# A change to a kernel

A Trainium2 kernel in raw Bass. Each change is traced through the code before it is run; then its result is given, and at the end why.

## The inputs

From the reference program:

~~~python
D_MODEL = 1024
BATCH = 1
SEQ = 512
DEPTH = 2
MEM_LEN = 256
NORM_EPS = 1e-6
RWKV_HEADS = 8
RWKV_HEAD_DIM = 64
RWKV_WIDTH = RWKV_HEADS * RWKV_HEAD_DIM
DECAY_LORA = 64
ICLR_LORA = 64
GATE_LORA = 128
RWKV_IN = 3 * RWKV_WIDTH + 2 * DECAY_LORA + 2 * ICLR_LORA + GATE_LORA
RWKV_SPLITS = [RWKV_WIDTH, 2 * RWKV_WIDTH, 3 * RWKV_WIDTH,
               3 * RWKV_WIDTH + 2 * DECAY_LORA,
               3 * RWKV_WIDTH + 2 * DECAY_LORA + 2 * ICLR_LORA]
SGU_WIDTH = D_MODEL // 2
SGU_GROUPS = 4
SGU_GROUP_DIM = SGU_WIDTH // SGU_GROUPS
SGU_CHUNK = 128
AB_IN = RWKV_IN + 2 * SGU_WIDTH
AB_OUT = RWKV_WIDTH + SGU_WIDTH
DIFF_HEADS = 8
DIFF_HEAD_DIM = 64
DIFF_V_DIM = 2 * DIFF_HEAD_DIM
DIFF_QK_WIDTH = DIFF_HEADS * 2 * DIFF_HEAD_DIM
DIFF_V_WIDTH = DIFF_HEADS * DIFF_V_DIM
DIFF_IN = 2 * DIFF_QK_WIDTH + DIFF_V_WIDTH
Q_BLOCK = 128
CROSS_HEADS = 4
CROSS_HEAD_DIM = D_MODEL // CROSS_HEADS
D_FF = 2816
CONV_WIDTH = 3
N_EVEN = (DEPTH + 1) // 2
N_ODD = DEPTH // 2
~~~

The reference program's inputs, by name, type and shape:

~~~text
x: float32 [1, 512, 1024]
mem: float32 [1, 256, 1024]
mem_norm: float32 [1024]
mix_norm: float32 [2, 1024]
cross_norm: float32 [2, 1024]
ffn_norm: float32 [2, 1024]
ab_w_in: float32 [1, 1024, 2944]
ab_shift_prev: float32 [1, 1920]
ab_shift_next: float32 [1, 1920]
rwkv_w0: float32 [1, 2, 512]
rwkv_w2: float32 [1, 2, 64, 512]
rwkv_a0: float32 [1, 2, 512]
rwkv_a2: float32 [1, 2, 64, 512]
rwkv_g2: float32 [1, 128, 512]
rwkv_k_k: float32 [1, 512]
rwkv_k_a: float32 [1, 512]
rwkv_r_k: float32 [1, 8, 64]
rwkv_out_gain: float32 [1, 8, 64]
sgu_v_gain: float32 [1, 512]
sgu_w_s: float32 [1, 4, 128, 128]
sgu_b: float32 [1, 4, 128]
ab_w_out: float32 [1, 1024, 1024]
diff_w_in: float32 [1, 1024, 3072]
diff_q_gain: float32 [1, 64]
diff_k_gain: float32 [1, 64]
diff_lambda_q1: float32 [1, 64]
diff_lambda_k1: float32 [1, 64]
diff_lambda_q2: float32 [1, 64]
diff_lambda_k2: float32 [1, 64]
diff_out_gain: float32 [1, 128]
diff_w_out: float32 [1, 1024, 1024]
cross_wq: float32 [2, 1024, 1024]
cross_wkv: float32 [2, 1024, 2048]
cross_q_gain: float32 [2, 256]
cross_k_gain: float32 [2, 256]
cross_wo: float32 [2, 1024, 1024]
ffn_w_up: float32 [2, 1024, 5632]
ffn_conv_w: float32 [2, 3, 5632]
ffn_conv_b: float32 [2, 5632]
ffn_w_down: float32 [2, 2816, 1024]
~~~

## The kernel

This version passes the check below. Parts that the changes do not touch are left out, as marked.

~~~python
import math
import concourse.bass as bass
from concourse import mybir
F32 = mybir.dt.float32
F32R = mybir.dt.float32r
ALU = mybir.AluOpType
ACT = mybir.ActivationFunctionType
AX = mybir.AxisListType
P = 128
D = 1024
DC = D // P
SEQ = 512
# ... lines 13 to 19 left out
NJ = RW // P
CH = 64
NCH = SEQ // CH
# ... lines 23 to 31 left out
VEC_TILES = [
    [("mix_norm", 16), ("ffn_conv_b", 88), ("cross_q_gain", 4), ("cross_k_gain", 4)],
    [("cross_norm", 16), ("ffn_norm", 16), ("mem_norm", 8), ("ab_shift_prev", 15),
     ("ab_shift_next", 15), ("rwkv_w0", 8), ("rwkv_a0", 8), ("rwkv_k_k", 4), ("rwkv_k_a", 4),
     ("rwkv_r_k", 4), ("rwkv_out_gain", 4), ("sgu_v_gain", 4), ("diff_out_gain", 1),
# ... lines 37 to 47 left out
RK = {m: (i * CH, CH) for i, m in enumerate(MASKS)}
RK["bones"] = (len(MASKS) * CH, P)
RK["reset"] = (len(MASKS) * CH + P, SEQ)
RK["ident2"] = (len(MASKS) * CH + P + SEQ, HD)
RK_W = len(MASKS) * CH + P + SEQ + HD
class Tally:
    def __init__(self, sem):
        self.sem, self.n = sem, 0
    def sig(self, instruction, by=1):
        instruction.then_inc(self.sem, by)
        self.n += by
        return self.n
def build(nc, a, out):
    sems = {}
    def S(name):
        if name not in sems:
            sems[name] = nc.alloc_semaphore(name)
        return sems[name]
# ... lines 66 to 72 left out
    def at(tag, x, n):
        s, b = base[tag, x]
        return s, b + n
    low = (nc.sbuf_base + 31) // 32 * 32
    def sb(name, shape, at, dt=F32):
# ... lines 78 to 87 left out
    SM = sb("SM", [P, 256], 117760)
# ... lines 89 to 99 left out
    ZS = [sb(f"ZS{c}", [P, SEQ], r2 + 2048 * c) for c in range(15)]
    KK = sb("KK", [P, NJ, SEQ], r2 + 30720)
    r3 = r2 + 38912
    names5 = ["GBR", "GKA", "GKR", "AI", "UU"]
    U5 = {n: sb(n, [P, 2, 8, CH], r3 + 4096 * i) for i, n in enumerate(names5)}
    GBR, GKA, GKR, AI, UU = (U5[n] for n in names5)
    TT = sb("TT", [P, 2, 8, CH], r3 + 20480)
    XX = sb("XX", [P, 2, 8, CH], r3 + 24576)
# ... lines 108 to 111 left out
    SQN = [sb(f"SQN{j}", [P, SEQ], r3 + 18432 + 2048 * j) for j in range(NJ)]
# ... lines 113 to 115 left out
    TMP = [sb(f"TMP{i}", [P, 2, SEQ], 4096 * i) for i in range(4)]
    AR = [sb(f"AR{i}", [P, 2, 2, SEQ], w0 + 16384 * i) for i in range(2)]
    BET = sb("BET", [P, 2, SEQ], w0 + 8192)
# ... lines 119 to 161 left out
    PS = nc.alloc_psum_tensor("PS", [P, 8, BANK], F32)
    def col(name, i=0, n=1):
        c = COL[name] + i
        return COLS[:, c:c + n]
    def rk(name, p0=0, p1=P):
        o, w = RK[name]
        return RC[p0:p1, o:o + w]
# ... lines 169 to 173 left out
    def gemm(name, w, groups, k0, k1, nb, late=False):
# ... lines 175 to 180 left out
        for gi, k in order:
# ... lines 182 to 190 left out
            else:
                used_at[i] = ("done", before + n)
        banks = sum(widths)
        gemms[name] = g_list
        shares(name, "g", done=banks, wused=use.get(name, 0), ev=banks)
# ... lines 196 to 200 left out
    gemm("zu", a["ab_w_in"][0], [[(1920, 512)]], 0, DC, 4)
# ... lines 202 to 204 left out
    def plan_tail(l):
        gemm(f"kk{l}", a["cross_wkv"][l], halves, 0, DC, MT)
# ... lines 207 to 219 left out
    class Engine:
# ... lines 221 to 225 left out
        def mine(self, instruction):
            self.own.sig(instruction)
        def wait_mine(self):
            self.e.wait_ge(self.own.sem, self.own.n)
# ... lines 230 to 254 left out
    def split_lo(V, upto):
        while V.split < min(upto, len(plan)):
            i = V.split
            V.e.wait_ge(S("w_hi"), i + 1)
            V.e.tensor_tensor(part(WLO[i % 3], i), part(WRAW[i % 2], i), part(WHI[i % 3], i).bitcast(F32),
                              ALU.subtract).then_inc(S("w_lo"), 1)
            V.split += 1
    def gemm_pe(T, name, hi, lo, tokens_out=True, nt=SEQ, operand=None, beside=None):
        e = T.e
        for i, gi, si in sorted((i, gi, si) for gi, g in enumerate(gemms[name]) for si, (i, _, _) in enumerate(g[0])):
# ... lines 265 to 272 left out
            for b in range(nb):
# ... lines 274 to 277 left out
                for kk in range(nk):
                    k = kb + kk
                    for q, (wt, ht) in enumerate(((WHI, hi), (WHI, lo), (WLO, hi))):
                        w = wt[i % 3]
                        if tokens_out:
                            l, r = ht(k)[:, b * P:b * P + P], w[:, kk, 0:width]
                        else:
                            l, r = w[:, kk, b * P:b * P + P], ht(k)[:, 0:nt]
                        mm = e.matmul(o, l, r, start=(si == 0 and kk == 0 and q == 0),
                                      stop=(si == len(steps) - 1 and kk == nk - 1 and q == 2))
                if si == len(steps) - 1:
                    mm.then_inc(sem(name, "done"), 1)
            if si < len(steps) - 1:
                mm.then_inc(sem(name, "wused"), 1)
    def gemm_side(E, name, split, evac, limit=None, beside=None):
        s = 0
        for gi, (steps, nb, banks) in enumerate(gemms[name]):
# ... lines 295 to 299 left out
            if evac is not None:
                for b in range(nb):
                    E.e.wait_ge(*at(name, "done", banks + b + 1))
# ... lines 303 to 305 left out
    banks_before, before = {}, {0: None, 4: None}
# ... lines 307 to 330 left out
    def norm_dve_front(V, tag, src, xn, nt):
        e = V.e
        e.wait_ge(*at(tag, "sq", nt))
        e.tensor_scalar(SM[:, 4:4 + nt], SM[:, 0:nt], 1.0 / D, EPS, ALU.mult, ALU.add).then_inc(sem(tag, "var"), 1)
# ... lines 335 to 337 left out
    def norm_dve_back(V, tag, nt, gain, hi, lo, b0=0, k0=0, k1=DC):
        e = V.e
        for k in range(k0, k1):
            e.wait_ge(*at(tag, "hi", k + 1))
            e.scalar_tensor_tensor(lo(k)[:, 0:nt * P], PS[:, b0 + k % 4, 0:nt * P], gain(k),
                                   hi(k)[:, 0:nt * P].bitcast(F32), ALU.mult, ALU.subtract).then_inc(sem(tag, "lo"), 1)
# ... lines 344 to 355 left out
    def var_tile_dve(V, tag, t):
        V.e.wait_ge(*at(tag, "sq", t + 1))
        V.e.tensor_scalar(SM[:, 4 + t:5 + t], SM[:, t:t + 1], 1.0 / D, EPS, ALU.mult, ALU.add).then_inc(sem(tag, "var"), 1)
# ... lines 359 to 361 left out
    def residual_and_norm_dve(V, name, tag):
        add = add_residual(V, name)
        def evac(gi, b, n):
            add(gi, b, n)
# ... lines 366 to 385 left out
    def add_residual(V, name):
        def evac(gi, b, n):
            o = X[:, b, gi * 512:gi * 512 + 512]
            V.e.tensor_tensor(o, o, PS[:, bank_base(name, gi) + b, :], ALU.add).then_inc(sem(name, "ev"), 1)
        return evac
    def group_sums_dve(V, tok, sq, t, w, ready=None):
# ... lines 392 to 394 left out
        V.mine(e.tensor_tensor(sq[:, :], tok[:, t, :], tok[:, t, :], ALU.mult))
        V.wait_mine()
        V.mine(e.tensor_reduce(SM[:, 32 + t * n:32 + t * n + n], sq[:, :].rearrange("p (g w) -> p g w", w=w),
                               AX.X, ALU.add))
        V.wait_mine()
    def group_var_dve(V, tag, nt, w, sums=32, var=96):
        n = nt * (D // w)
        V.e.tensor_scalar(SM[:, var:var + n], SM[:, sums:sums + n], 1.0 / w, EPS, ALU.mult, ALU.add)\
            .then_inc(sem(tag, "gvar"), 1)
    def group_scale_dve(V, tag, tok, t, w, rstd=160):
# ... lines 405 to 434 left out
    def group_norm_pool(G, tag, nt, w, o=0):
# ... lines 436 to 449 left out
    def turn_split_act(A):
        for k in range(DC):
            A.e.wait_ge(*at("dq", "ttp", k + 1))
            for c in range(2):
                r = slice(DHD * c, DHD * c + DHD)
# ... lines 455 to 462 left out
    def half(hh):
        return slice(HD * hh, HD * hh + HD)
    ZR, ZK, ZV, ZW, ZA, ZG = 0, 4, 8, 12, 13, 14
    ZN = 15
    def zf_act(A):
        def evac(gi, b, n):
            c = gi * 4 + b
            A.e.activation(ZS[c][:, :], PS[:, b, :], ACT.Copy, scale=SM[:, 200 + c:201 + c]).then_inc(S("zf_main"), 1)
        return evac
    def zf_dve(V):
        def evac(gi, b, n):
            c = gi * 4 + b
            V.e.wait_ge(S("zf_main"), n + 1)
            V.mine(V.e.scalar_tensor_tensor(ZS[c][:, 1:SEQ], PS[:, b, 0:SEQ - 1], col("ab_shift_prev", c),
                                            ZS[c][:, 1:SEQ], ALU.mult, ALU.add))
            V.wait_mine()
            V.e.scalar_tensor_tensor(ZS[c][:, 0:SEQ - 1], PS[:, b, 1:SEQ], col("ab_shift_next", c),
                                     ZS[c][:, 0:SEQ - 1], ALU.mult, ALU.add).then_inc(sem("zf", "ev"), 1)
        return evac
    def zu_act(A):
        def evac(gi, b, n):
            A.e.activation(UG[:, b, :], PS[:, b, :], ACT.Gelu_apprx_tanh).then_inc(sem("zu", "ev"), 1)
        return evac
    def zu_beside_act(A):
        def beside(s):
            if s == 0:
                A.e.wait_ge(*at("zf", "ev", ZN))
                A.e.activation(ZS[ZW][:, :], ZS[ZW][:, :], ACT.Tanh).then_inc(S("rw0_tanh"), 1)
                A.e.activation(ZS[ZG][:, :], ZS[ZG][:, :], ACT.Tanh, scale=0.5).then_inc(S("rw0_tanh"), 1)
                A.e.wait_ge(S("wst_tp"), 1)
                A.e.activation(WST[:, :, :], PS[:, 4, :].rearrange("p (g q) -> p g q", g=4), ACT.Copy).then_inc(S("wst"), 1)
            else:
                for j in range(NJ):
                    A.e.wait_ge(S("rw0_ss"), j + 1)
                    A.e.activation(SQN[j][:, :], PS[:, 4 + j, :], ACT.Sqrt, bias=SM[:, 24:25]).then_inc(S("rw0_norm"), 1)
        return beside
    def zu_beside_dve(V):
        e = V.e
        def beside(s):
            if s == 0:
                e.wait_ge(*at("zf", "ev", ZN))
                for j in range(NJ):
                    V.mine(e.tensor_scalar(KK[:, j, :], ZS[ZK + j][:, :], col("rwkv_k_k", j), None, ALU.mult))
                V.wait_mine()
                for j in range(NJ):
                    e.tensor_tensor(SQN[j][:, :], KK[:, j, :], KK[:, j, :], ALU.mult).then_inc(S("rw0_sq"), 1)
            else:
                e.wait_ge(S("rw0_tanh"), 2)
                e.tensor_scalar(ZS[ZG][:, :], ZS[ZG][:, :], 0.5, 0.5, ALU.mult, ALU.add)
                for j in range(NJ):
# ... lines 513 to 519 stand in the diff
            if s == 0:
                T.e.wait_ge(S("c_in"), C_IN)
                for g in range(SGU_G):
                    mm = T.e.transpose(PS[:, 4, g * P:g * P + P], WS[:, g, :], ident)
                mm.then_inc(S("wst_tp"), 1)
            else:
                T.e.wait_ge(S("wst"), 1)
                for j in range(NJ):
                    T.e.wait_ge(S("rw0_sq"), j + 1)
                    T.e.matmul(PS[:, 4 + j, :], rk("bones"), SQN[j][:, :], start=True, stop=True).then_inc(S("rw0_ss"), 1)
        return beside
    def rw0_pe(T):
        e = T.e
        e.wait_ge(S("rw0_tanh"), 1)
        e.wait_ge(S("rw0_norm"), NJ)
        lora_pe(e, 0, 0, 6)
        lora_pe(e, 0, 1, 4)
    def rw0_act(A):
        e = A.e
        e.wait_ge(S("w_lo"), fence)
        prep_tanh_act(e, 0, 0, 6)
        prep_tanh_act(e, 0, 1, 4)
        prep_exp_act(e, 0)
# ... lines 543 to 550 stand in the diff
            A.e.activation(VG[:, b, :], PS[:, b, :], ACT.Gelu_apprx_tanh).then_inc(sem("zv", "ev"), 1)
            A.e.wait_ge(*at("zv", "ev", b + 1))
            if b > 0:
                A.e.wait_ge(S("sgu_sq"), b)
            A.e.activation(SQ1[:, :], VG[:, b, :], ACT.Square, accum_out=SM[:, b:b + 1]).then_inc(S("sgu_sq"), 1)
        return evac
    def zv_dve(V):
        e = V.e
        def scale(t):
            e.wait_ge(S("sgu_rstd"), t + 1)
            e.tensor_scalar(VG[:, t, :], VG[:, t, :], SM[:, 8 + t:9 + t], None, ALU.mult).then_inc(S("sgu_vg"), 1)
        def evac(gi, b, n):
            e.wait_ge(S("sgu_sq"), b + 1)
            e.tensor_scalar(SM[:, 4 + b:5 + b], SM[:, b:b + 1], 1.0 / 512, EPS, ALU.mult, ALU.add)\
                .then_inc(S("sgu_var"), 1)
            if b > 0:
                scale(b - 1)
            if b == NT - 1:
# ... lines 569 to 582 left out
    def mix0_dve(V):
        e = V.e
        def low_part(g):
            e.wait_ge(S("sgu_hi"), g + 1)
            e.tensor_tensor(HLO[4 + g][:, :], BT[g % 2][:, :], HHI[4 + g][:, :].bitcast(F32), ALU.subtract)\
                .then_inc(S("sgu_lo"), 1)
        for g in range(SGU_G):
# ... lines 590 to 593 left out
            V.mine(e.scalar_tensor_tensor(b[:, :].rearrange("p (n q) -> p n q", n=NT),
                                          PS[:, 4 + g, :].rearrange("p (n q) -> p n q", n=NT), col("sgu_v_gain", g),
                                          SGUB[:, g, :].unsqueeze(1).to_broadcast([P, NT, P]), ALU.mult, ALU.add))
# ... lines 597 to 601 left out
    def mix0_pe(T):
        e = T.e
        e.wait_ge(S("wst"), 1)
        e.wait_ge(S("p_lorafree"), 2)
        for t in range(NT):
            for j in range(NJ):
                mm = e.transpose(PS[:, 4 + t, j * P:j * P + P], ZS[ZV + j][:, t * P:t * P + P], ident)
# ... lines 609 to 620 left out
    def xs(x):
        return slice(CH * x, CH * x + CH)
    def chunk(t, x):
        return slice(t * P + x * CH, t * P + x * CH + CH)
    def banks2(b, c0, n):
        return PS[:, b:b + 2, c0:c0 + n]
    def units(tile):
        return tile.rearrange("p (b t) k -> p b t k", b=2)
    def mask8(name):
        return rk(name).unsqueeze(1).to_broadcast([P, 8, CH])
    def mask24(name):
        return rk(name).unsqueeze(1).unsqueeze(1).to_broadcast([P, 2, NT, CH])
    def lora_pe(e, j, which, b0):
        for d in range(2):
            mm = e.matmul(PS[:, b0 + d, :], WL2[half(d), which, j * P:j * P + P], ZS[ZW + which][half(d), :],
                          start=True, stop=True)
        mm.then_inc(S("p_lora"), 1)
    def gram_pe(T, j):
# ... lines 639 to 644 stand in the diff
            for t in range(NT):
                for hh in range(2):
                    for x in range(2):
                        mm = e.matmul(PS[xs(x), 4 + hh, (d * NT + t) * CH:(d * NT + t) * CH + CH],
                                      ar[half(hh), d, 0, chunk(t, x)], BET[half(hh), d, chunk(t, x)], start=True, stop=True)
        mm.then_inc(S("p_a"), 1)
        for l, d, b in ((BET, 0, 6), (BET, 1, 0), (KAP, 0, 4), (KAP, 1, 6)):
            if l is KAP:
                e.wait_ge(S("p_afree" if d == 0 else "p_bfree"), 2 * j + (2 if d == 0 else 1))
            elif j > 0:
                e.wait_ge(S("p_yfree" if d == 0 else "p_pfree"), j)
            for t in range(NT):
                for hh in range(2):
                    for x in range(2):
                        mm = e.matmul(PS[xs(x), b + hh, t * P:t * P + P].rearrange("p (s k) -> p s k", s=2),
                                      l[half(hh), d, chunk(t, x)], ar[half(hh), d, 0:2, chunk(t, x)], start=True, stop=True)
            mm.then_inc(S("p_g"), 1)
    def chain_pe(e, j, i):
# ... lines 663 to 677 left out
            e.wait_ge(S("c_yfree"), j * STEPS + i - 1)
        for d in range(2):
            slot = d if i < NCH // 2 else 1 - d
            for hh in range(2):
                mm = e.matmul(PS[half(hh), 5, slot * CH:slot * CH + CH], QT[half(hh), d, o[d][1], :],
                              RT[half(hh), d, o[d][0] * CH:o[d][0] * CH + CH], start=True, stop=True)
        mm.then_inc(S("c_y"), 1)
    def chain_dve(e, j, i):
        if i < STEPS:
            e.wait_ge(S("c_mm"), j * (STEPS - 1) + i)
            s = QT[:, :, :, :].rearrange("p d c v -> p (d c) v")[:, i:16 - i:15 - 2 * i, :]
            e.tensor_tensor(s, s, PS[:, 4, 0:2 * HD].rearrange("p (d v) -> p d v", d=2), ALU.add).then_inc(S("c_state"), 1)
        e.wait_ge(S("c_y"), j * STEPS + i)
        lo, hi = min(i, NCH - 1 - i), max(i, NCH - 1 - i)
        y = YL[:, j, :].rearrange("p (c t) -> p c t", t=CH)[:, lo:hi + 1:hi - lo, :]
        e.tensor_tensor(y, y, PS[:, 5, 0:2 * CH].rearrange("p (d t) -> p d t", d=2), ALU.add).then_inc(S("c_yfree"), 1)
    def side_pe(T, j, s):
        e = T.e
# ... lines 696 to 702 stand in the diff
                e.wait_ge(S("p_bonfree"), j + 1)
                lora_pe(e, j + 1, 0, 6)
        elif s == 3:
            if j + 1 < NJ:
                e.wait_ge(S("p_lorafree"), 2 * j + 3)
                lora_pe(e, j + 1, 1, 6)
        elif s == 4:
            if j + 1 < NJ:
                e.wait_ge(S("p_lorafree"), 2 * j + 4)
            else:
                e.wait_ge(S("p_bonfree"), j + 1)
            for d in range(2):
                for t in range(NT):
                    for hh in range(2):
                        mm = e.transpose(PS[:, 6 + hh, (d * NT + t) * HD:(d * NT + t) * HD + HD],
                                         AR[j % 2][half(hh), d, 0, t * P:t * P + P], KC[half(hh), HD * hh:HD * hh + HD])
            mm.then_inc(S("p_tok"), 1)
        elif s in (5, 6):
            e.wait_ge(S("p_tokfree"), 3 * j + s - 4)
            for d in range(2):
                for t in range(NT):
                    mm = e.transpose(PS[:, 6 + d, t * P:t * P + P], (BET, KAP)[s - 5][:, d, t * P:t * P + P], ident)
            mm.then_inc(S("p_tok"), 1)
        elif s == 8:
            e.wait_ge(S("p_tokfree"), 3 * j + 3)
            for d in range(2):
                for u in range(8):
                    hh, t = divmod(u, NT)
                    for x in range(2):
                        mm = e.matmul(PS[xs(x), 6 + d, u * CH:u * CH + CH], GKA[xs(x), d, u, :],
                                      VTK[xs(x), t, j * P + HD * hh:j * P + HD * hh + HD], start=True, stop=True)
                mm.then_inc(S("p_x0"), 1)
    def pair_pe(T, j):
        e = T.e
        gram_pe(T, j)
        for lv in range(LV):
            for d in range(2):
                e.wait_ge(S(f"p_u{d}"), j * (LV + 1) + lv + 1)
                if lv == 0 and d == 0:
                    e.wait_ge(S("p_bfree"), 2 * j + 2)
                if lv == 0 and d == 1 and j > 0:
                    e.wait_ge(S("p_qfree"), j)
                for u in range(8):
                    for x in range(2):
                        mm = e.matmul(PS[xs(x), 2 * d, u * CH:u * CH + CH], AI[xs(x), d, u, :], UU[xs(x), d, u, :],
                                      start=True, stop=True)
                mm.then_inc(S("p_x"), 1)
            side_pe(T, j, 2 * lv)
            if j > 0 and 1 <= 2 * lv <= STEPS:
                chain_pe(e, j - 1, 2 * lv)
            for d in range(2):
                e.wait_ge(S("p_xm"), 2 * (j * LV + lv) + d + 1)
                if lv == 0:
                    e.wait_ge(S("p_tt"), 2 * j + d + 1)
                else:
                    e.wait_ge(S(f"p_t{d}"), j * (LV - 1) + lv)
                for u in range(8):
                    for x in range(2):
                        mm = e.matmul(PS[xs(x), 2 * d, u * CH:u * CH + CH], TT[xs(x), d, u, :], XX[xs(x), d, u, :],
                                      start=True, stop=True)
                mm.then_inc(S(f"p_un{d}"), 1)
                if lv < LV - 1:
                    for u in range(8):
                        for x in range(2):
                            mm = e.matmul(PS[xs(x), 2 * d + 1, u * CH:u * CH + CH], XX[xs(x), d, u, :], TT[xs(x), d, u, :],
                                          start=True, stop=True)
                    mm.then_inc(S(f"p_tn{d}"), 1)
            side_pe(T, j, 2 * lv + 1)
            if j > 0 and 2 * lv + 1 <= STEPS:
                if lv == 0:
                    e.wait_ge(S("p_gfree"), 2 * j + 1)
                chain_pe(e, j - 1, 2 * lv + 1)
# ... lines 775 to 782 left out
        def tail(b, col0, d, l, r, first, last):
            for t in range(NT):
                for x in range(2):
                    for hh in range(2):
                        mm = e.matmul(PS[half(hh), b + x, col0 + t * CH:col0 + t * CH + CH], l(d, hh, t, x), r(d, hh, t, x),
                                      start=first == "each" or first == "bank" and t == 0,
                                      stop=last == "each" or last == "bank" and t == NT - 1)
# ... lines 790 to 802 left out
            e.wait_ge(S("p_wuc"), 2 * j + d + 1)
            mm = tail(4, d * 256, d, w, gbr, "each", "each")
        mm.then_inc(S("p_r"), 1)
        tail(6, 0, 0, uu, gbr, "", "")
        tail(6, 0, 1, uu, gbr, "", "bank").then_inc(S("p_y"), 1)
        tail(0, 0, 0, w, bp, "each", "each")
        tail(0, 256, 1, w, bp, "each", "each").then_inc(S("p_p"), 1)
        for d in range(2):
            for t in range(NT):
                for l, r, first in ((bp, uu, True), (kp, v, False)):
                    for x in range(2):
                        for hh in range(2):
                            mm = e.matmul(PS[half(hh), 2 + x, d * 256 + t * CH:d * 256 + t * CH + CH], l(d, hh, t, x),
                                          r(d, hh, t, x), start=first, stop=not first)
        mm.then_inc(S("p_q"), 1)
    def chain_end_pe(T):
        for i in range(1, NCH):
# ... lines 820 to 831 stand in the diff
                             bias=SM[:, 216 + 8 * which + n:217 + 8 * which + n])
# ... lines 833 to 841 stand in the diff
        if s == 1:
            e.wait_ge(S("p_bonmm"), j + 1)
            e.activation(BON[j][:, :], PS[:, 6, :], ACT.Copy).then_inc(S("p_bonfree"), 1)
        elif s in (2, 3):
            if j + 1 < NJ:
                prep_tanh_act(e, j + 1, s - 2, 6)
        elif s == 4:
            e.wait_ge(S("p_tok"), 3 * j + 1)
            for d in range(2):
                i = e.activation(units(AXT[:, d, :, 0:HD]),
                                 banks2(6, d * 256, 256).rearrange("p b (t k) -> p b t k", k=HD), ACT.Copy)
            i.then_inc(S("p_tokfree"), 1)
        elif s in (5, 6):
            e.wait_ge(S("p_tok"), 3 * j + s - 3)
            for d in range(2):
                i = e.activation((BPD, KPD)[s - 5][:, d, :, :], PS[:, 6 + d, :].rearrange("p (t k) -> p t k", k=P), ACT.Copy)
            i.then_inc(S("p_tokfree"), 1)
# ... lines 859 to 866 left out
    def pair_act(A, j):
        e = A.e
        for lv in range(LV):
            side_act(A, j, 2 * lv)
            for d in range(2):
                e.wait_ge(S(f"p_un{d}"), j * LV + lv + 1)
                e.activation(UU[:, d, :, :], PS[:, 2 * d, :].rearrange("p (u k) -> p u k", k=CH), ACT.Copy)\
                    .then_inc(S(f"p_u{d}"), 1)
                if lv < LV - 1:
                    e.wait_ge(S(f"p_tn{d}"), j * (LV - 1) + lv + 1)
                    e.activation(TT[:, d, :, :], PS[:, 2 * d + 1, :].rearrange("p (u k) -> p u k", k=CH), ACT.Copy)\
                        .then_inc(S(f"p_t{d}"), 1)
            side_act(A, j, 2 * lv + 1)
        for d in range(2):
            e.wait_ge(S("p_wu"), 2 * j + d + 1)
            e.activation(WU[d][:, :, :], PS[:, 2 * d:2 * d + 2, :].rearrange("p b (u k) -> p (b u) k", k=P), ACT.Copy)\
                .then_inc(S("p_wuc"), 1)
        e.wait_ge(S("p_y"), j + 1)
        e.activation(YL[:, j, :].rearrange("p (t x i) -> p t x i", t=NT, x=2),
                     banks2(6, 0, 256).rearrange("p x (t i) -> p t x i", i=CH), ACT.Copy).then_inc(S("p_yfree"), 1)
        e.wait_ge(S("p_q"), j + 1)
        if j > 0:
            e.wait_ge(S("c_y"), j * STEPS)
        for d in range(2):
            i = e.activation(QT[:, d, :, :].rearrange("p (t x) v -> p t x v", x=2),
                             banks2(2, d * 256, 256).rearrange("p x (t v) -> p t x v", v=HD), ACT.Copy)
        i.then_inc(S("p_qfree"), 1)
# ... lines 894 to 933 stand in the diff
        e = V.e
        e.wait_ge(S("p_a"), j + 1)
        for d in range(2):
            e.tensor_tensor(units(AI[:, d, :, :]), banks2(4, d * 256, 256).rearrange("p b (t k) -> p b t k", k=CH),
                            mask24(M_LT[d]), ALU.mult).then_inc(S("p_afree"), 1)
        for d, b in ((0, 6), (1, 0)):
            e.wait_ge(S("p_g"), 4 * j + d + 1)
            V.mine(e.tensor_tensor(units(UU[:, d, :, :]), part2(b, 0), mask24(M_U1[d]), ALU.mult))
            e.tensor_tensor(units(GBR[:, d, :, :]), part2(b, 1), mask24(M_INC[d]), ALU.mult).then_inc(S("p_bfree"), 1)
        e.wait_ge(S("p_afree"), 2 * j + 2)
        for d in range(2):
            V.mine(e.tensor_tensor(AI[:, d, :, :], AI[:, d, :, :], mask8("ident2"), ALU.add))
            V.wait_mine()
            e.tensor_tensor(UU[:, d, :, :], UU[:, d, :, :], mask8("ident2"), ALU.add).then_inc(S(f"p_u{d}"), 1)
        for d in range(2):
            e.tensor_tensor(TT[:, d, :, :], AI[:, d, :, :], mask8(M_T1[d]), ALU.mult).then_inc(S("p_tt"), 1)
    def gram_k_dve(V, j):
        e = V.e
        for d, b in ((0, 4), (1, 6)):
            e.wait_ge(S("p_g"), 4 * j + d + 3)
            e.tensor_tensor(units(GKA[:, d, :, :]), part2(b, 0), mask24(M_UT[d]), ALU.mult)
            e.tensor_tensor(units(GKR[:, d, :, :]), part2(b, 1), mask24(M_INC[d]), ALU.mult).then_inc(S("p_gfree"), 1)
    def tail_dve(V, j):
        e = V.e
        e.wait_ge(S("p_r"), j + 1)
        for d in range(2):
            i = e.tensor_tensor(RT[:, d, :].rearrange("p (t x i) -> p t x i", t=NT, x=2),
                                banks2(4, d * 256, 256).rearrange("p x (t i) -> p t x i", i=CH),
                                AR[j % 2][:, d, 1, :].rearrange("p (t x i) -> p t x i", t=NT, x=2), ALU.add)
        i.then_inc(S("p_rfree"), 1)
        e.wait_ge(S("p_p"), j + 1)
        for d in range(2):
            i = e.tensor_tensor(PT[:, d, :, :].rearrange("p (t x) v -> p t x v", x=2),
# ... lines 967 to 974 stand in the diff
            prev = ecl(d, j)[:, lo + back:hi + back].unsqueeze(2).to_broadcast([P, NCH - 1, HD])
            p = PT[:, d, lo:hi, :]
            i = e.tensor_tensor(p, p, prev, ALU.mult)
            if d == 1:
                i.then_inc(S("p_pt"), 1)
            r = RT[:, d, lo * CH:hi * CH].rearrange("p (c t) -> p c t", t=CH)
            i = e.tensor_tensor(r, r, prev, ALU.mult)
            if d == 1:
                i.then_inc(S("p_rt"), 1)
    def pair_dve(V, j):
        e = V.e
        gram_dve(V, j)
        for lv in range(LV):
            for d in range(2):
                e.wait_ge(S("p_x"), 2 * (j * LV + lv) + d + 1)
                e.tensor_tensor(XX[:, d, :, :], PS[:, 2 * d, :].rearrange("p (u k) -> p u k", k=CH),
# ... lines 991 to 1010 stand in the diff
        e = T.e
        for j in range(NJ):
            e.wait_ge(S("f_sq"), j + 1)
            e.matmul(PS[:, j, :], rk("bones"), YQ[j][:, :], start=True, stop=True).then_inc(S("f_mm"), 1)
            e.matmul(PS[:, 4 + j, :], WL2[:, 2, j * P:j * P + P], ZS[ZG][:, :], start=True, stop=True)\
                .then_inc(S("f_mm"), 1)
        e.wait_ge(S("f_norm"), NJ)
        e.wait_ge(S("f_gate"), NJ)
    def fin_act(A):
        e = A.e
        for j in range(NJ):
            e.activation(YQ[j][:, :], YL[:, j, :], ACT.Square).then_inc(S("f_sq"), 1)
        for j in range(NJ):
            e.wait_ge(S("f_mm"), 2 * j + 1)
            e.activation(YQ[4 + j][:, :], PS[:, j, :], ACT.Sqrt, scale=1.0 / HD, bias=SM[:, 25:26])\
                .then_inc(S("f_norm"), 1)
            e.wait_ge(S("f_mm"), 2 * j + 2)
# ... lines 1028 to 1032 left out
    def fin_dve(V):
        e = V.e
        for j in range(NJ):
            V.mine(e.tensor_tensor(BON[j][:, :], BON[j][:, :], ZS[ZV + j][:, :], ALU.mult))
        for j in range(NJ):
            y = YQ[4 + j]
            e.wait_ge(S("f_norm"), j + 1)
            V.mine(e.reciprocal(y[:, :], y[:, :]))
            V.wait_mine()
            V.mine(e.tensor_tensor(y[:, :], y[:, :], YL[:, j, :], ALU.mult))
            V.wait_mine()
            V.mine(e.scalar_tensor_tensor(y[:, :], y[:, :], col("rwkv_out_gain", j), BON[j][:, :], ALU.mult, ALU.add))
# ... lines 1045 to 1049 left out
        for j in range(NJ):
            e.wait_ge(S("f_hi"), j + 1)
            e.tensor_tensor(HLO[j][:, :], YQ[4 + j][:, :], HHI[j][:, :].bitcast(F32), ALU.subtract)\
# ... lines 1053 to 1091 left out
    def xattn_act(A, l):
        e, xa = A.e, f"xa{l}"
        for t in range(NT + 2):
            if t < NT:
                e.wait_ge(*at(xa, "xmx", t + 1))
                for h in range(XH):
                    e.activation(EX[t % 2][:, h, :], PS[:, 4 * (t % 2) + h // 2, (h % 2) * MEM:(h % 2) * MEM + MEM],
                                 ACT.Exp, scale=SC, bias=SM[:, 40 + 4 * (t % 2) + h:41 + 4 * (t % 2) + h],
# ... lines 1100 to 1111 left out
    def xattn_dve(V, l):
        e, xa = V.e, f"xa{l}"
        for t in range(NT + 2):
            b = 4 * (t % 2)
            if t < NT:
# ... lines 1117 to 1119 left out
                for q in range(2):
                    V.mine(e.tensor_reduce(SM[:, 32 + b + 2 * q:34 + b + 2 * q],
# ... lines 1122 to 1125 left out
                V.mine(e.reciprocal(SM[:, 56 + b:60 + b], SM[:, 48 + b:52 + b]))
# ... lines 1127 to 1130 left out
            if t >= 2:
                for q in range(2):
                    o = (slice(None), slice(4 * q, 4 * q + 4), slice((t - 2) * P, (t - 1) * P))
                    e.wait_ge(*at(xa, "xohi", 2 * (t - 2) + q + 1))
                    e.tensor_tensor(LOS[o], xout(q), HIS[o].bitcast(F32), ALU.subtract).then_inc(sem(xa, "xolo"), 1)
# ... lines 1136 to 1139 left out
    def up_act(A, l, h):
        name = f"up{l}{h}"
        def evac(gi, b, n):
# ... lines 1143 to 1147 left out
            A.e.activation(dst[:, :], PS[:, b, :], ACT.Identity, scale=convw(l, 1, cc),
                           bias=col("ffn_conv_b", l * 44 + cc)).then_inc(sem(name, "main"), 1)
# ... lines 1150 to 1156 left out
    def up_dve(V, l, h):
        name = f"up{l}{h}"
        def evac(gi, b, n):
# ... lines 1160 to 1163 left out
            V.mine(V.e.scalar_tensor_tensor(dst[:, 1:SEQ], PS[:, b, 0:SEQ - 1], convw(l, 0, cc), dst[:, 1:SEQ],
                                            ALU.mult, ALU.add))
            V.wait_mine()
            V.e.scalar_tensor_tensor(dst[:, 0:SEQ - 1], PS[:, b, 1:SEQ], convw(l, 2, cc), dst[:, 0:SEQ - 1],
                                     ALU.mult, ALU.add).then_inc(sem(name, "ev"), 1)
            if b >= 2:
# ... lines 1170 to 1174 left out
                V.e.tensor_tensor(GLO[i][:, :], SG[b - 2][:, :], GHI[i][:, :].bitcast(F32), ALU.subtract)\
# ... lines 1176 to 1213 left out
    def dattn_act(A):
# ... lines 1215 to 1233 left out
        for m in range(NM + 3):
            if m < NM:
# ... lines 1236 to 1238 left out
                for c in range(2):
                    e.activation(SS[m % 3][:, c, :], SS[m % 3][:, c, :], ACT.Exp, scale=DSC, bias=sx(m, 2 + c),
# ... lines 1241 to 1245 left out
    def dattn_dve(V):
        e = V.e
        def first(m):
# ... lines 1249 to 1252 left out
            for c in range(2):
                e.wait_ge(S("dl"), 2 * m + c + 1)
                o = 384 - P * t
                e.tensor_tensor_reduce(SS[m % 3][:, c, :], PS[:, b + c, :], BIAS[h % 2][:, o:o + SEQ], 1.0, -3e38,
                                       ALU.add, ALU.max, sx(m, c)).then_inc(S("ds"), 1)
            e.wait_ge(S("ds"), 2 * m + 2)
            e.tensor_scalar(sx(m, 2, 2), sx(m, 0, 2), -DSC, None, ALU.mult).then_inc(S("dmx"), 1)
        def second(m):
            e.wait_ge(S("de"), 2 * m + 2)
            V.mine(e.reciprocal(sx(m, 6, 2), sx(m, 4, 2)))
            V.wait_mine()
            V.mine(e.scalar_tensor_tensor(sx(m, 8), sx(m, 4), SM[:, 26:27], sx(m, 7), ALU.mult, ALU.mult))
# ... lines 1265 to 1267 left out
            e.scalar_tensor_tensor(AT[m % 2][:, :], SS[m % 3][:, 1, :], sx(m, 8), SS[m % 3][:, 0, :],
                                   ALU.mult, ALU.add).then_inc(S("dat"), 1)
        def square(m):
# ... lines 1271 to 1274 left out
            V.mine(e.tensor_tensor_reduce(SQO[:, :], o, o, 1.0, 0.0, ALU.mult, ALU.add,
                                          SM[:, 96 + h * NT + t:97 + h * NT + t]))
            if t == NT - 1:
                V.wait_mine()
                hs = slice(128 + h * NT, 128 + h * NT + NT)
                e.tensor_scalar(SM[:, hs], SM[:, 96 + h * NT:96 + h * NT + NT], 1.0 / P, EPS, ALU.mult, ALU.add)\
# ... lines 1281 to 1286 left out
        for m in range(NM + 4):
            if m < NM:
                first(m)
# ... lines 1290 to 1310 left out
    def dout_dve(V):
        e = V.e
        for k in range(DC):
            e.wait_ge(*at("do", "hi", k + 1))
            e.scalar_tensor_tensor(HLO[k][:, :], PS[:, 4 + k % 4, :], SM[:, 27:28], HHI[k][:, :].bitcast(F32), ALU.mult,
                                   ALU.subtract).then_inc(sem("do", "tev"), 1)
# ... lines 1317 to 1319 left out
    def load_vectors(e):
# ... lines 1321 to 1323 left out
        for i, tile in enumerate(VEC_TILES):
            row = 0
            for name, rows in tile:
# ... lines 1327 to 1331 left out
                else:
                    if name == "ffn_conv_w":
                        v = src.rearrange("l t (r p) -> (l t r) p", p=P)[(i - 2) * 88:(i - 1) * 88, :]
                    elif name in ("rwkv_r_k", "rwkv_out_gain"):
# ... lines 1336 to 1368 left out
    def setup_pool(G):
        G.mine(G.e.memset(SM[:, 24:25], 1e-12))
        G.mine(G.e.memset(SM[:, 25:26], EPS))
        G.mine(G.e.memset(SM[:, 16:24], -0.5))
# ... lines 1373 to 1377 left out
    def factors_dve(V):
        e = V.e
        e.wait_ge(S("v_tp"), 5)
        V.mine(e.tensor_copy(COLS[:, P:5 * P], PS[:, 1, :]))
        V.wait_mine()
        V.mine(e.tensor_tensor(SM[:, 200:215], col("ab_shift_prev", 0, 15), col("ab_shift_next", 0, 15), ALU.add))
        V.wait_mine()
        e.tensor_scalar(SM[:, 200:215], SM[:, 200:215], -1.0, 1.0, ALU.mult, ALU.add)
        e.tensor_scalar(SM[:, 216:224], col("rwkv_w0", 0, 8), 0.5, None, ALU.mult)
        e.tensor_scalar(SM[:, 224:232], col("rwkv_a0", 0, 8), 0.5, None, ALU.mult)
        e.tensor_scalar(SM[:, 232:236], col("rwkv_k_a", 0, 4), -1.0, 1.0, ALU.mult, ALU.add)
        e.tensor_scalar(SM[:, 27:28], col("diff_out_gain"), 1.0 - LAMBDA_INIT, None, ALU.mult)\
            .then_inc(S("factors"), 1)
    def lambda_dve(V):
        e = V.e
        e.wait_ge(S("c_in"), C_IN)
        for i in range(2):
            V.mine(e.tensor_tensor(LAM[:, P * i:P * i + HD], LAM[:, P * i:P * i + HD], LAM[:, P * i + HD:P * i + P], ALU.mult))
        V.wait_mine()
        for i in range(2):
            e.tensor_reduce(SM[:, 28 + i:29 + i], LAM[:, P * i:P * i + HD], AX.X, ALU.add).then_inc(S("lam_dot"), 1)
        e.wait_ge(S("lam_exp"), 1)
        V.mine(e.tensor_tensor(SM[:, 26:27], SM[:, 29:30], SM[:, 28:29], ALU.subtract))
        V.wait_mine()
        e.tensor_scalar(SM[:, 26:27], SM[:, 26:27], -LAMBDA_INIT, None, ALU.add)
    def lambda_act(A):
        A.e.wait_ge(S("lam_dot"), 2)
        A.e.activation(SM[:, 28:30], SM[:, 28:30], ACT.Exp).then_inc(S("lam_exp"), 1)
    def gcol(name, l=0):
        return lambda k: col(name, l * DC + k)
# ... lines 1408 to 1414 left out
    for l in range(2):
# ... lines 1416 to 1423 left out
        shares(f"kk{l}", "hs", hsum=4 * MT)
# ... lines 1425 to 1438 left out
    def tensor_program(T):
# ... lines 1440 to 1442 left out
        gemm_pe(T, "zu", hhi, hlo, tokens_out=False, beside=zu_beside_pe(T))
# ... lines 1444 to 1452 left out
        for l in range(2):
# ... lines 1454 to 1472 left out
            gemm_pe(T, f"kk{l}", mhi, mlo)
# ... lines 1474 to 1487 left out
    def scalar_program(A):
# ... lines 1489 to 1497 left out
        side("zu", zu_act(A), fence, zu_beside_act(A))
# ... lines 1499 to 1508 left out
        for l in range(2):
            if l == 1:
# ... lines 1511 to 1513 left out
                turn_act(A, "dk", lambda k: KF[:, k, :], NT, lambda k: col("diff_k_gain"))
# ... lines 1515 to 1528 left out
            side(f"kk{l}", head_sums_act(A, f"kk{l}", to_tok(KTOK), 64))
            norm_act_back(A, f"nx{l}", NT, gcol("cross_norm", l), hhi, 4)
            side(f"xq{l}", head_sums_act(A, f"xq{l}", to_tok(QTOK), 32))
            turn_act(A, f"xk{l}", lambda k: KFT[:, k, :], MT, lambda k: col("cross_k_gain", 2 * l + k % 2))
            side(f"kv{l}", copy_out(A, f"kv{l}", to_tok(VMEM)))
            turn_act(A, f"xqn{l}", lambda k: QFT[:, k, :], NT, lambda k: col("cross_q_gain", 2 * l + k % 2))
# ... lines 1535 to 1541 left out
    def vector_program(V):
# ... lines 1543 to 1552 left out
        side("zu", None, fence, zu_beside_dve(V))
# ... lines 1554 to 1563 left out
        for l in range(2):
# ... lines 1565 to 1582 left out
            norm_dve_back(V, f"m{l}", MT, gcol("mem_norm"), mhi, mlo, 4 * l)
            V.meet()
            norm_dve_front(V, f"nx{l}", X, XN, NT)
            side(f"kk{l}")
            norm_dve_back(V, f"nx{l}", NT, gcol("cross_norm", l), hhi, hlo, 4)
            head_norm_dve(V, f"xk{l}", f"kk{l}", KTOK, MT, 32)
            side(f"xq{l}")
            head_norm_dve(V, f"xqn{l}", f"xq{l}", QTOK, NT, 0)
            side(f"kv{l}")
            V.meet()
            xattn_dve(V, l)
            side(f"xo{l}", residual_and_norm_dve(V, f"xo{l}", f"nf{l}"))
            norm_dve_back(V, f"nf{l}", NT, gcol("ffn_norm", l), hhi, hlo, 4)
            for h in range(2):
                side(f"up{l}{h}", up_dve(V, l, h))
                side(f"dn{l}{h}", residual_and_norm_dve(V, "dn01", "n1") if (l, h) == (0, 1)
                     else add_residual(V, f"dn{l}{h}"))
    def pool_program(G):
# ... lines 1601 to 1608 stand in the diff
        for l in range(2):
            if l == 1:
                group_norm_pool(G, "dk", NT, DHD)
                group_norm_pool(G, "dq", NT, DHD)
                G.meet()
                for h in range(DH):
                    G.e.wait_ge(*at("do", "gvar", h + 1))
                    G.e.tensor_tensor(SM[:, 160 + h * NT:160 + h * NT + NT], SM[:, 128 + h * NT:128 + h * NT + NT],
                                      SM[:, 16:20], ALU.pow).then_inc(sem("do", "grstd"), 1)
                G.meet()
                G.e.wait_ge(*at("do", "ttp", DC))
            if l == 0:
                G.e.dma_start(DIST[:, :], a["dist"]).then_inc(S("dist_in"), 16)
            G.e.dma_start(MRAW[:, :, :], a["mem"][0].rearrange("(t p) d -> p t d", p=P)).then_inc(S("mem_in"), 16)
            norm_pool(G, f"m{l}", MT)
            G.meet()
            norm_pool(G, f"nx{l}", NT)
            group_norm_pool(G, f"xk{l}", MT, XD, 32)
# ... lines 1627 to 1667 left out
def host_constants():
    import numpy as np
    i = np.arange(P)
    p, f = i[:, None] % CH, i[None, :CH]
# ... lines 1672 to 1674 left out
    for lv in range(2, 7):
        level = same(1 << lv) & ~same(1 << (lv - 1))
        c[f"Xf{lv}"] = (level & (p < f)) | (p == f)
        c[f"Xb{lv}"] = (level & (p > f)) | (p == f)
    p, f = i[:, None], i[None, :]
    c["bones"] = same(HD)
    c["reset"] = np.broadcast_to((np.arange(SEQ) % CH != 0)[None, :], (P, SEQ))
# ... lines 1682 to 1687 left out
_INS = ['x', 'mem', 'mem_norm', 'mix_norm', 'cross_norm', 'ffn_norm', 'ab_w_in', 'ab_shift_prev', 'ab_shift_next',
        'rwkv_w0', 'rwkv_w2', 'rwkv_a0', 'rwkv_a2', 'rwkv_g2', 'rwkv_k_k', 'rwkv_k_a', 'rwkv_r_k', 'rwkv_out_gain',
# ... lines 1690 to 1704 left out
~~~

## The check

Each version is built for the chip and then run in the instruction-level simulator with its race detector on. The run must end, and the outputs must be finite and agree with the reference within bounds. A version can fail by a data race, a semaphore race, a deadlock, NaN or inf, wrong values, a read of memory that it has not written, or a refusal by the build. The simulator fills memory that was never written with NaN and refuses most reads of bytes that still belong to an earlier tile.

## Change 1, to the kernel above

~~~diff
--- before.py
+++ after.py
@@ -513,7 +513,7 @@
                     e.wait_ge(S("rw0_norm"), j + 1)
                     V.mine(e.reciprocal(SQN[j][:, :], SQN[j][:, :]))
                     V.wait_mine()
-                    V.mine(e.tensor_tensor(KK[:, j, :], KK[:, j, :], SQN[j][:, :], ALU.mult))
+                    e.tensor_tensor(KK[:, j, :], KK[:, j, :], SQN[j][:, :], ALU.mult).then_inc(S("kk"), 1)
         return beside
     def zu_beside_pe(T):
         def beside(s):
@@ -543,8 +543,9 @@
     def rw0_dve(V):
         e = V.e
         e.wait_ge(S("w_lo"), fence)
-        prep_sum_dve(V, 0)
+        prep_scan_dve(V, 0)
         e.wait_ge(*at("zu", "done", 4))
+        prep_key_dve(V, 0)
         prep_scale_dve(V, 0)
     def zv_act(A):
         def evac(gi, b, n):
@@ -639,6 +640,7 @@
         e = T.e
         ar = AR[j % 2]
         e.wait_ge(S("p_fm"), j + 1)
+        e.wait_ge(S("p_bet"), j + 1)
         if j > 0:
             e.wait_ge(S("p_rfree"), j)
         for d in range(2):
@@ -696,7 +698,7 @@
         if s == 1:
             e.wait_ge(S("p_gfree"), 2 * (j + 1))
             for d in range(2):
-                mm = e.matmul(PS[:, 6, :], rk("bones"), TMP[0][:, d, :], start=(d == 0), stop=(d == 1))
+                mm = e.matmul(PS[:, 6, :], rk("bones"), TMP[1][:, d, :], start=(d == 0), stop=(d == 1))
             mm.then_inc(S("p_bonmm"), 1)
         elif s == 2:
             if j + 1 < NJ:
@@ -820,12 +822,11 @@
             chain_pe(T.e, NJ - 1, i)
         T.e.wait_ge(S("c_yfree"), NJ * STEPS)
     def prep_tanh_act(e, j, which, b0):
-        if which == 0:
-            if j > 0:
-                e.wait_ge(S("p_bonmm"), j)
+        if j > 0:
+            e.wait_ge(S("p_fm"), j)
+        if which == 1 and j > 0:
+            e.wait_ge(S("p_bonmm"), j)
         e.wait_ge(S("p_lora"), 2 * j + which + 1)
-        if which == 1 and j > 0:
-            e.wait_ge(S("p_fm"), j)
         for d in range(2):
             n = d * NJ + j
             i = e.activation(TMP[which][:, d, :], PS[:, b0 + d, :], ACT.Tanh, scale=0.5,
@@ -833,9 +834,8 @@
         i.then_inc(S("p_lorafree"), 1)
     def prep_exp_act(e, j):
         e.wait_ge(S("p_c"), j + 1)
-        e.activation(TMP[3][:, :, :], TMP[3][:, :, :], ACT.Exp).then_inc(S("p_e"), 1)
         e.activation(TMP[0][:, :, :], TMP[2][:, :, :], ACT.Exp).then_inc(S("p_e"), 1)
-        e.wait_ge(S("p_e"), 3 * j + 2)
+        e.wait_ge(S("p_e"), 2 * j + 1)
         e.activation(TMP[2][:, :, :], TMP[2][:, :, :], ACT.Exp, scale=-1.0).then_inc(S("p_e"), 1)
     def side_act(A, j, s):
         e = A.e
@@ -894,40 +894,63 @@
     def ecl(d, j):
         o = (128 if d == 0 else 64) + j * NCH
         return SM[:, o:o + NCH]
-    def prep_sum_dve(V, j):
+    def prep_scan_dve(V, j):
         e = V.e
         e.wait_ge(S("p_lorafree"), 2 * j + 1)
         V.mine(e.tensor_scalar(TMP[0][:, :, :], TMP[0][:, :, :], -0.5 * DECAY, -0.5 * DECAY, ALU.mult, ALU.add))
-        e.wait_ge(S("p_lorafree"), 2 * j + 2)
-        V.mine(e.tensor_scalar(TMP[1][:, :, :], TMP[1][:, :, :], 0.5, 0.5, ALU.mult, ALU.add))
         V.wait_mine()
-        V.mine(e.tensor_tensor_scan(TMP[2][:, 0, :], rk("reset"), TMP[0][:, 0, :], 0.0, ALU.mult, ALU.add))
-        V.mine(e.tensor_tensor_scan(TMP[2][:, 1, ::-1], rk("reset"), TMP[0][:, 1, ::-1], 0.0, ALU.mult, ALU.add))
-        V.wait_mine()
-        e.tensor_tensor(TMP[3][:, :, :], TMP[2][:, :, :], TMP[0][:, :, :], ALU.subtract).then_inc(S("p_c"), 1)
+        e.tensor_tensor_scan(TMP[2][:, 0, :], rk("reset"), TMP[0][:, 0, :], 0.0, ALU.mult, ALU.add)
+        e.tensor_tensor_scan(TMP[2][:, 1, ::-1], rk("reset"), TMP[0][:, 1, ::-1], 0.0, ALU.mult, ALU.add)\
+            .then_inc(S("p_c"), 1)
     def both(ap):
         return ap.unsqueeze(1).to_broadcast([P, 2, SEQ])
+    def prep_key_dve(V, j):
+        e = V.e
+        r, k = both(ZS[ZR + j][:, :]), both(ZS[ZK + j][:, :])
+        e.wait_ge(S("p_rate"), j + 1)
+        V.mine(e.tensor_scalar(TMP[3][:, :, :], TMP[1][:, :, :], col("rwkv_k_a", j), SM[:, 232 + j:233 + j], ALU.mult, ALU.add))
+        V.wait_mine()
+        V.mine(e.tensor_tensor(TMP[3][:, :, :], TMP[3][:, :, :], k, ALU.mult))
+        e.wait_ge(S("p_bk"), j + 1)
+        V.wait_mine()
+        e.scalar_tensor_tensor(TMP[1][:, :, :], TMP[3][:, :, :], col("rwkv_r_k", j), r, ALU.mult, ALU.mult)
     def prep_scale_dve(V, j):
         e = V.e
-        r, k, kk, ar = both(ZS[ZR + j][:, :]), both(ZS[ZK + j][:, :]), both(KK[:, j, :]), AR[j % 2]
-        e.wait_ge(S("p_e"), 3 * j + 1)
-        e.scalar_tensor_tensor(ar[:, :, 0, :], kk, -1.0, TMP[3][:, :, :], ALU.mult, ALU.mult)
-        e.wait_ge(S("p_e"), 3 * j + 2)
-        V.mine(e.tensor_tensor(ar[:, :, 1, :], r, TMP[0][:, :, :], ALU.mult))
+        r, ar = both(ZS[ZR + j][:, :]), AR[j % 2]
+        chunks = lambda ap: ap.rearrange("p (c t) -> p c t", t=CH)
+        e.wait_ge(S("kk"), j + 1)
+        e.wait_ge(S("p_e"), 2 * j + 1)
+        for d, to, by, first in ((0, slice(1, CH), slice(0, CH - 1), slice(0, 1)),
+                                 (1, slice(0, CH - 1), slice(1, CH), slice(CH - 1, CH))):
+            e.scalar_tensor_tensor(chunks(ar[:, d, 0, :])[:, :, to], chunks(KK[:, j, :])[:, :, to], -1.0,
+                                   chunks(TMP[0][:, d, :])[:, :, by], ALU.mult, ALU.mult)
+            e.tensor_scalar(chunks(ar[:, d, 0, :])[:, :, first], chunks(KK[:, j, :])[:, :, first], -1.0, None, ALU.mult)
+        e.tensor_tensor(ar[:, :, 1, :], r, TMP[0][:, :, :], ALU.mult)
         for d, last in ((0, CH - 1), (1, 0)):
-            V.mine(e.tensor_copy(ecl(d, j), TMP[0][:, d, last::CH]))
-        e.wait_ge(S("p_e"), 3 * j + 3)
-        V.wait_mine()
-        V.mine(e.tensor_scalar(TMP[3][:, :, :], TMP[1][:, :, :], col("rwkv_k_a", j), SM[:, 232 + j:233 + j], ALU.mult, ALU.add))
+            e.tensor_copy(ecl(d, j), TMP[0][:, d, last::CH])
+        e.wait_ge(S("p_e"), 2 * j + 2)
         if j > 0:
             e.wait_ge(S("p_tok"), 3 * j)
-        V.mine(e.tensor_tensor(BET[:, :, :], kk, TMP[1][:, :, :], ALU.mult))
-        V.wait_mine()
-        V.mine(e.tensor_tensor(TMP[3][:, :, :], TMP[3][:, :, :], k, ALU.mult))
-        V.wait_mine()
-        e.scalar_tensor_tensor(TMP[0][:, :, :], TMP[3][:, :, :], col("rwkv_r_k", j), r, ALU.mult, ALU.mult)
-        e.tensor_tensor(BET[:, :, :], BET[:, :, :], TMP[2][:, :, :], ALU.mult)
         e.tensor_tensor(KAP[:, :, :], TMP[3][:, :, :], TMP[2][:, :, :], ALU.mult).then_inc(S("p_fm"), 1)
+    def beta_pool(G, j):
+        e = G.e
+        e.wait_ge(S("p_lorafree"), 2 * j + 2)
+        e.tensor_scalar(TMP[1][:, :, :], TMP[1][:, :, :], 0.5, 0.5, ALU.mult, ALU.add).then_inc(S("p_rate"), 1)
+        e.wait_ge(S("p_rate"), j + 1)
+        e.wait_ge(S("kk"), j + 1)
+        if j > 0:
+            e.wait_ge(S("p_tok"), 3 * j - 1)
+        e.tensor_tensor(BET[:, :, :], both(KK[:, j, :]), TMP[1][:, :, :], ALU.mult).then_inc(S("p_bk"), 1)
+        e.wait_ge(S("p_bk"), j + 1)
+        e.wait_ge(S("p_e"), 2 * j + 2)
+        e.tensor_tensor(BET[:, :, :], BET[:, :, :], TMP[2][:, :, :], ALU.mult).then_inc(S("p_bet"), 1)
+    def rw0_pool(G):
+        G.e.wait_ge(*at("zu", "done", 4))
+        beta_pool(G, 0)
+    def pair_pool(G):
+        for j in range(1, NJ):
+            beta_pool(G, j)
+            decay(G.e, j - 1)
     def part2(b, s):
         return PS[:, b:b + 2, :].rearrange("p b (t s k) -> p b t s k", s=2, k=CH)[:, :, :, s, :]
     def gram_dve(V, j):
@@ -967,8 +990,7 @@
                                 banks2(0, d * 256, 256).rearrange("p x (t v) -> p t x v", v=HD),
                                 rk("ident2").unsqueeze(1).unsqueeze(1).to_broadcast([P, NT, 2, HD]), ALU.add)
         i.then_inc(S("p_pfree"), 1)
-    def decay_dve(V, j):
-        e = V.e
+    def decay(e, j):
         e.wait_ge(S("p_rfree"), j + 1)
         e.wait_ge(S("p_pfree"), j + 1)
         for d, (lo, hi, back) in enumerate(((1, NCH, -1), (0, NCH - 1, 1))):
@@ -991,20 +1013,16 @@
                                 mask8(f"X{'fb'[d]}{lv + 2}"), ALU.mult).then_inc(S("p_xm"), 1)
             if lv == 0:
                 gram_k_dve(V, j)
-                if j > 0:
-                    decay_dve(V, j - 1)
             for s in (2 * lv, 2 * lv + 1):
                 if j > 0 and 1 <= s <= STEPS:
                     chain_dve(e, j - 1, s)
-            if lv == 2 and j + 1 < NJ:
-                prep_sum_dve(V, j + 1)
-            if lv == 3 and j + 1 < NJ:
-                prep_scale_dve(V, j + 1)
+            if j + 1 < NJ and lv >= 2:
+                (prep_scan_dve, prep_key_dve, prep_scale_dve)[lv - 2](V, j + 1)
         tail_dve(V, j)
     def chain_end_dve(V):
         e = V.e
         e.wait_ge(S("p_yfree"), NJ)
-        decay_dve(V, NJ - 1)
+        decay(e, NJ - 1)
         for i in range(1, NCH):
             chain_dve(e, NJ - 1, i)
     def fin_pe(T):
@@ -1601,8 +1619,10 @@
         load_constants(G.e)
         setup_pool(G)
         norm_pool(G, "n0", NT)
+        rw0_pool(G)
         sgu_pool(G)
         G.meet()
+        pair_pool(G)
         G.meet()
         G.e.wait_ge(S("f_mm"), 2 * NJ)
         G.e.wait_ge(S("f_out"), NJ)
~~~

### Trace

1. The hunks in order.
   - `zu_beside_dve`: the last write of `KK[:, j]` now signals `kk` instead of the engine's own count.
   - `rw0_dve`: scan, wait for `zu` done, key, scale.
   - `gram_pe`: extra wait on `p_bet`.
   - `side_pe` s=1: the bonus matmul reads `TMP[1]`, not `TMP[0]`.
   - `prep_tanh_act`: `p_fm` for both, `p_bonmm` only for which=1.
   - `prep_exp_act`: two exps per pair instead of three.
   - prep split: `prep_scan_dve`, `prep_key_dve`, `prep_scale_dve`; BET moves to `beta_pool`; new `p_rate`, `p_bk`, `p_bet`.
   - `decay` takes an engine; Pool runs it for pairs 0 to 2.
   - `pair_dve`: levels 2, 3, 4 call the three parts.
   - `pool_program`: `rw0_pool` and `pair_pool`.

2. `kk`. Four DVE increments, j=0..3, in order. `prep_scale_dve` and `beta_pool` both wait `kk >= j + 1`, so for j=0 the first product is done and for j=3 all four are. DVE is strict FIFO by the Trainium skill's PSUM page, so value j+1 means exactly products 0..j. The preceding reciprocal is still followed by `V.wait_mine()`.

3. `p_e`. The first exp writes `TMP[0]` and makes 2j+1. ACT waits 2j+1, then overwrites `TMP[2]` and makes 2j+2. DVE waits 2j+1 before reading `TMP[0]` and 2j+2 before `KAP` reads `TMP[2]`; Pool waits 2j+2. For j=0: 1, 2; j=3: 7, 8. No old 3j count remains in the printed lines.

4. Values of AR. The old `TMP[3]` was c minus w, an exclusive sum within a chunk of 64. Forward: position t takes exp(c) at t-1 for t=1..63, and t=0 takes exp(0)=1, the plain `-1.0` product. Backward: the scan runs on `::-1`, with the reset at t%64=63; t=0..62 take t+1, and t=63 takes 1. The slices match, and all 64 positions of every chunk are written.

5. Is `TMP[0]` overwritten early, now that which=0 no longer waits for `p_bonmm`? The bonus matmul reads `TMP[1]` now. The last readers of `TMP[0]` in pair j-1 are the AR product and the `ecl` copies, issued before the `KAP` product that signals `p_fm`. `prep_tanh_act(j, 0)` waits `p_fm >= j`. Covered.

6. `TMP[1]` has four users. ACT tanh (`p_lorafree` 2j+2), then Pool halves it (`p_rate`), DVE reads it after `p_rate`, Pool's BET product reads it and signals `p_bk`, and DVE overwrites it with the bonus term only after `p_bk >= j + 1` and `wait_mine`. PE reads it at s=1 after `p_gfree >= 2(j+1)`, signalled by later DVE instructions. The next tanh waits `p_bonmm >= j`. Each handover has a wait.

7. `TMP[2]`: Pool's final BET product reads it and DVE's next scan writes it. Does anything order those? `gram_pe(j)` waits `p_bet >= j + 1`; later in the pair, at s=2, PE issues `lora_pe(j + 1, 0, 6)` and signals `p_lora`; ACT waits for that and signals `p_lorafree` 2(j+1)+1; `prep_scan_dve(j + 1)` waits for it. The order is transitive. The DVE reads of `TMP[2]` and `TMP[3]` by `KAP` lie behind `p_fm`, which ACT waits for in the same path.

8. BET and KAP. BET's previous readers are the grams of j-1 and the s=5 transposes, which bring `p_tok` to 3(j-1)+2 = 3j-1: Pool waits exactly that. KAP is read at s=6, 3j: DVE waits that. In `beta_pool` the second BET product reads the first one's output behind `p_bk >= j + 1`. For j=0 BET shares space with the weight area; `rw0_pool` waits for `zu` done 4, and `p_lorafree` 2 comes from ACT after its `w_lo` wait on `fence`. Both old guards hold.

9. `decay` on Pool. For j=1,2,3 it handles pairs 0,1,2; DVE handles 3. Inputs: RT and PT behind `p_rfree` and `p_pfree` j+1; `ecl` was written by DVE well before those signals. All operands are SBUF, so Pool may take them. The signal sits on the d=1 instruction only; each Q7 core takes instructions in order, and an instruction completes only when all eight cores have, so d=0 is finished too. No Pool instruction here reads partitions another core wrote, which is the hazard the skill's GPSIMD page warns of.

10. `p_pt` and `p_rt` now have two incrementers. Can DVE's fourth arrive before Pool's third? DVE runs `chain_dve(e, 2, s)` through pair 3, waiting for `c_mm` and `c_y`. The waits inside `chain_pe` are left out, but `p_pt` and `p_rt` exist for that consumer; given them, DVE's decay follows Pool's third increment. The next `tail_dve` write of RT and PT waits for PE results issued after the same chain.

11. Deadlock, j=0 prologue. Pool's `rw0_pool` needs `p_lorafree` 2 and `kk` 1, then signals `p_bk`; DVE's key waits for it after having signalled `p_c`; ACT's exps need `p_c` only. Pool's last wait is `p_e` 2. No cycle, and `sgu_pool` follows it.

12. Deadlock, pair j. The masks run Xf2..Xf6, so LV is 5 and the tuple index is 0, 1, 2. At level 3 DVE waits `p_bk` j+2; Pool needs `p_tok` 3j+2 from s=5, in the second half of level 2 on PE. DVE reached level 3 through `p_x` of level 3, which PE issues after that. At level 4 DVE waits `p_tok` 3j+3, s=6, in level 3. `p_c` is still signalled at level 2, so ACT's exps, whose call is left out, get it no later. Pool's order beta(j+1), then decay(j), matches time: beta runs late in pair j, decay at the start of pair j+1, before `chain_pe(j, 1)`.

13. AR of pair j+1 is written at level 4 into the other slot, whose last readers were pair j-1's matmuls and `tail_dve`. PE waited `p_rfree >= j` before gram j, and DVE has since waited for PE. Closed.

14. Four semaphores are added; the total cannot be formed here. No new tile is added.

15. Forecast: no fault found. The riskiest new access is Pool's read of `TMP[2]` against the next DVE scan, closed by `e.wait_ge(S("p_bet"), j + 1)` in `gram_pe` through `p_lora` and `p_lorafree`. The residual risk is in the left-out waits of `chain_pe` and the place of `prep_exp_act`. The version is expected to pass.

Verdict before the run: it passes the check (chance of passing: 85 in 100).

### Result

The version passed the check. It also gave the right result on a Trainium2 chip.

## Why change 1 passed

A near version deadlocked:

~~~text
DeadlockException: Deadlock detected!
simulate(): machine quiescent with 19 timeline(s) still parked — deadlock:
  core 0 I-11907: parked on SemWait { wait: SyncWait { sync_type: semaphore, id: 166, ant_name: Some("p_un0"), wait_mode: sem_ge_imm, wait_value: Some(5), wait_reg: None }, receive_overhead_ns: 8 }
  core 0 I-14166: parked on SemWait { wait: SyncWait { sync_type: semaphore, id: 235, ant_name: Some("p_rate"), wait_mode: sem_ge_imm, wait_value: Some(2), wait_reg: None }, receive_overhead_ns: 7 }
[cut]
~~~

From that version to this one:

~~~diff
--- before.py
+++ after.py
@@ -950,6 +950,6 @@
     def pair_pool(G):
         for j in range(1, NJ):
+            beta_pool(G, j)
             decay(G.e, j - 1)
-            beta_pool(G, j)
     def part2(b, s):
         return PS[:, b:b + 2, :].rearrange("p b (t s k) -> p b t s k", s=2, k=CH)[:, :, :, s, :]
~~~

The likeliest break is Pool's order. DVE runs `prep_key_dve(V, 1)` inside pair 0, at level 3, where `e.wait_ge(S("p_rate"), j + 1)` asks for 2. `tail_dve(V, 0)`, which signals `p_rfree` and `p_pfree`, comes only after all levels. Pool must therefore run `beta_pool(G, 1)` before `decay(G.e, 0)`, which waits for both at 1. In `pair_pool` the call `beta_pool(G, j)` stands first, and its own waits can all be met during pair 0: `p_lorafree` 4, `kk` 2, `p_tok` 2 from `s == 5`, and `p_e` 4, whose call in pair 0 is left out.

The near version has the two calls the other way round. Its message fits: the wait on `p_rate` for 2 is most likely DVE's in `prep_key_dve(V, 1)`, since Pool increments `p_rate` just before its own wait for that value. The wait on `p_un0` for 5 is ACT at pair 0, level 4, as 0 * 5 + 4 + 1. So Pool waits for DVE's tail and DVE for Pool's rate. The rule comes from the code: an in-order engine must not put a wait on a later phase before the signal that this phase needs.

The trace in hindsight. The forecast was right. Step 12 decided it: "Pool's order beta(j+1), then decay(j), matches time", with the waits `p_tok` 3j+2 and 3j+3 counted correctly; the near version breaks exactly that order. Step 10 rested on the left-out waits of `chain_pe` for `p_pt` and `p_rt`, step 12 on the left-out call of `prep_exp_act` for later pairs, and step 8 on the unprinted layout of the weight area. The passing run settles those doubts for the simulator, and the right result on the chip agrees.

To carry over. When work moves to another engine's in-order queue, check that no wait for the end of a phase stands there ahead of a signal that the same phase still needs; test it at the first pair with real semaphore values.
